# A change to a kernel

A Trainium2 kernel in Tile. Each change is traced through the code before it is run; then its result is given, and at the end why.

## The inputs

From the reference program:

~~~python
D_MODEL = 2048
BATCH = 1
SEQ = 256
DEPTH = 1
DEC_BATCH = 8
DEC_SEQ = 4
PAST_LEN = 2048
PAGE_SIZE = 128
LRU_WIDTH = D_MODEL // 2
LRU_BLOCKS = 8
LRU_BS = LRU_WIDTH // LRU_BLOCKS
LRU_C = 8.0
CONV_W = 4
GLA_HEADS = 4
GLA_DK = D_MODEL // 4 // GLA_HEADS
GLA_DV = D_MODEL // 2 // GLA_HEADS
GLA_RANK = 16
GLA_TAU = 16.0
GLA_CHUNK = 64
MLSTM_HEADS = 4
MLSTM_WIDTH = D_MODEL // 2
MLSTM_DH = MLSTM_WIDTH // MLSTM_HEADS
MLSTM_QKV_BS = 4
MLSTM_NB = MLSTM_WIDTH // MLSTM_QKV_BS
MLSTM_CHUNK = 64
D_FF = 4 * D_MODEL
N_BRANCH = 3
EPS = 1e-6
SPLIT_SIZES = (LRU_WIDTH, GLA_HEADS * GLA_DK, GLA_HEADS * GLA_DK, GLA_HEADS * GLA_DV, GLA_RANK,
               GLA_HEADS * GLA_DV, MLSTM_WIDTH, MLSTM_WIDTH, 2 * MLSTM_HEADS, N_BRANCH * D_MODEL)
D_IN = (LRU_WIDTH + 2 * GLA_HEADS * GLA_DK + 2 * GLA_HEADS * GLA_DV + GLA_RANK
        + 2 * MLSTM_WIDTH + 2 * MLSTM_HEADS + N_BRANCH * D_MODEL)
kernel_name = 'hybrid_rglru_gla_mlstm_decoder_step'
~~~

The reference program's inputs, by name, type and shape:

~~~text
x_prompt: float32 [1, 256, 2048]
x_sample: float32 [8, 4, 2048]
c_prompt: float32 [1, 2048]
c_sample: float32 [8, 2048]
state_lru_h: float32 [1, 8, 1024]
state_lru_conv: float32 [1, 8, 3, 1024]
state_gla: float32 [1, 8, 4, 128, 256]
state_mlstm_C: float32 [1, 8, 4, 256, 256]
state_mlstm_n: float32 [1, 8, 4, 256]
state_mlstm_m: float32 [1, 8, 4]
state_mlstm_conv: float32 [1, 8, 3, 1024]
w_ada: float32 [1, 2048, 12288]
b_ada: float32 [1, 12288]
g_norm1: float32 [1, 2048]
g_norm2: float32 [1, 2048]
w_in: float32 [1, 2048, 12312]
lru_conv_w: float32 [1, 4, 1024]
lru_conv_b: float32 [1, 1024]
lru_w_a: float32 [1, 8, 128, 128]
lru_b_a: float32 [1, 1024]
lru_w_x: float32 [1, 8, 128, 128]
lru_b_x: float32 [1, 1024]
lru_lam: float32 [1, 1024]
gla_w_g2: float32 [1, 16, 512]
gla_b_g: float32 [1, 512]
gla_g_norm: float32 [1, 256]
ml_conv_w: float32 [1, 4, 1024]
ml_conv_b: float32 [1, 1024]
ml_w_q: float32 [1, 256, 4, 4]
ml_w_k: float32 [1, 256, 4, 4]
ml_w_v: float32 [1, 256, 4, 4]
ml_b_if: float32 [1, 8]
ml_g_norm: float32 [1, 256]
w_br_lru: float32 [1, 1024, 2048]
w_br_gla: float32 [1, 1024, 2048]
w_br_ml: float32 [1, 1024, 2048]
w_out: float32 [1, 2048, 2048]
w_ff1: float32 [1, 2048, 8192]
w_ff2: float32 [1, 8192, 2048]
g_final: float32 [2048]
~~~

## The kernel

This version passes the check below. Parts that the changes do not touch are left out, as marked.

~~~python
import math
from contextlib import ExitStack, contextmanager, nullcontext
import concourse.bass as bass
import concourse.tile as tile
from concourse import mybir
from concourse._compat import with_exitstack
F32 = mybir.dt.float32
F32R = mybir.dt.float32r
AF = mybir.ActivationFunctionType
ALU = mybir.AluOpType
AX = mybir.AxisListType
P = 128
D = 2048
KT = D // P
NP = 256
NB = 8
TS = 4
NS = NB * TS
N = NP + NS
# ... lines 20 to 31 left out
def _offsets(spec):
    off, at = {}, 0
# ... lines 34 to 39 left out
B_LRU, B_Q, B_GATE, B_MX, B_MO, B_MG = 0, 2, 6, 8, 10, 12
@with_exitstack
def trunk(ctx, tc, io):
    nc = tc.nc
    PSUM = bass.MemoryType.PSUM
    V, S, G, T, Q = nc.vector, nc.scalar, nc.gpsimd, nc.tensor, nc.sync
    cp = ctx.enter_context(tc.tile_pool(name="cp", bufs=1))
    big = ctx.enter_context(tc.tile_pool(name="big", bufs=1))
    wp = ctx.enter_context(tc.tile_pool(name="wp", bufs=3))
    sp = ctx.enter_context(tc.tile_pool(name="sp", bufs=2))
    pm = ctx.enter_context(tc.tile_pool(name="pm", bufs=4, space=PSUM))
    px = ctx.enter_context(tc.tile_pool(name="px", bufs=2, space=PSUM))
    pi = ctx.enter_context(tc.tile_pool(name="pi", bufs=1, space=PSUM))
    pa = ctx.enter_context(tc.tile_pool(name="pa", bufs=1, space=PSUM))
    ring = ctx.enter_context(tc.tile_pool(name="ring", bufs=1))
# ... lines 55 to 59 left out
    def slot(i, dt=F32):
        shape = [P, 2, 8, N] if dt == F16 else [P, 8, N]
        return big.tile(shape, dt, tag=f"s{i}", name=nm(f"s{i}"))
    def flat(t):
        return t.rearrange("p a n -> p (a n)")
# ... lines 65 to 68 left out
    def sc(shape, tag, bufs=2):
# ... lines 70 to 72 left out
    first = 144
# ... lines 74 to 77 left out
    def Pm(n):
        a, w = POFF[n]
        return par[:, a:a + w]
    ident, eye = C("ident"), C("eye")
    ones = cp.tile([P, P], F32, tag="ones", name="ones")
# ... lines 83 to 95 left out
        def f(h):
            T.matmul(p[:, 0:w], ident[:, 32 * h:32 * h + 1].to_broadcast([P, P]), r[:, 0:w], start=True, stop=True)
        return f
    at = {"raw": (None,), "hi": (None,), "lo": (None,), "n": 0}
    bufs = {"raw": 3, "hi": 3, "lo": 3}
# ... lines 101 to 106 left out
            return sp.tile([P, 1028], dt, tag="st", name=nm("st"), bufs=2)[:, 0:1024]
# ... lines 108 to 110 left out
        return [weight_tile(n) for n in ("raw", "hi", "lo")]
    def stream(w, blk, act, kt, evac, g0=0, width=512, ahead=True, k0=0, kg=2, behind=None, banks=None):
        nm_t = width // P
        pss = banks or [pm.tile([P, 512], F32, tag="mm", name=nm("mm")) for _ in range(nm_t)]
        for g in range(k0 // kg, kt // kg):
            with tc.high_priority() if ahead else nullcontext():
                raw, hi, lo = (t.rearrange("p (k m) -> p k m", k=kg) for t in weight_tiles())
# ... lines 118 to 120 left out
                    pace["lo"] = V.tensor_tensor(out=lo, in0=raw, in1=hi.bitcast(F32), op=ALU.subtract)
            def part(m, kk, i):
                k = kg * g + kk
                ps, ms = pss[m][:, :N], slice(m * P, (m + 1) * P)
# ... lines 125 to 135 left out
            if behind and g == 1:
                for m in range(nm_t):
                    for kk in range(kg):
                        for i in range(2):
                            with tc.issue_after(pace["last"].ins):
                                part(m, kk, i)
            for m in range(nm_t):
                for kk in range(kg):
                    for i in range(2 if behind and g == 1 else 0, 3):
                        part(m, kk, i)
                if g == kt // kg - 1:
                    with tc.high_priority():
                        evac(m, pss[m][:, :N])
            yield
    def power_of_two(p, n, of, keep=None):
        q, t, u = (of[:, i:i + 1] for i in (4, 5, 6))
        V.tensor_reduce(out=q, in_=p[:, 0:n], axis=AX.X, op=ALU.add)
        if keep is not None:
# ... lines 154 to 158 left out
    def rows_total(of, n, p=None):
        p = misc() if p is None else p
        T.matmul(p[:, 0:n], words(ones, 1, BF16), words(of[:, 0:n], 1, BF16), start=True, stop=True)
# ... lines 162 to 164 left out
    def in_order():
        traced = nc.cur_bb.bb.instructions
        n = len(traced)
        yield
        for i in traced[n:]:
            if i.engine in queued:
                tc.add_manual_dep(i, queued[i.engine].name, mybir.DependencyInfo(mybir.DependencyClass.NoSync, mybir.DependencyReason.DATA),
                                  reason="in_order")
            if i.engine in (mybir.EngineType.PE, mybir.EngineType.Activation, mybir.EngineType.DVE):
                queued[i.engine] = i
    taken = {"n": 0, "of": 0}
    def bank():
        taken["n"] += 1
        return longp() if taken["of"] and taken["n"] % taken["of"] == 0 else pm.tile([P, 512], F32, tag="mm", name=nm("mm"))
    class Block:
        def __init__(self, w, blk, width, g0=0, by_act=(0, 2), branch=None):
            self.w, self.blk, self.g0, self.by_act, self.branch = w, blk, g0, by_act, branch
            self.nm_t, self.kg = width // P, 1024 // width
# ... lines 183 to 189 stand in the diff
        def scale(self):
            self.t, self.u = power_of_two(self.p, 4, self.of, None if self.branch is None else self.of[:, 0:1])
            if self.branch in pipe["sums"]:
                self.weigh()
        def weigh(self):
            z = pipe["sums"]["z"]
            V.scalar_tensor_tensor(z, self.of[:, 0:1], pipe["sums"][self.branch], z, ALU.mult, ALU.add)
# ... lines 197 to 203 stand in the diff
        def start(self, act, back, factor):
            if self.branch is not None:
                self.weigh()
            self.c = self.of[:, 7:8]
            V.scalar_tensor_tensor(self.c, self.t, factor, back, ALU.mult, ALU.mult)
            self.act = act
            self.ps = [bank() for _ in range(self.nm_t)]
        def multiply(self, g, hi, lo, ms, kks):
            hi, lo = (t_.rearrange("p (k m) -> p k m", k=self.kg) for t_ in (hi, lo))
            for m in ms:
                for kk in kks:
                    k = self.kg * g + kk
                    xh, xl = self.act(k)
                    for i, (a, x) in enumerate(((hi, xh), (hi, xl), (lo, xh))):
                        pace["last"] = T.matmul(self.ps[m][:, :N], a[:, kk, m * P:(m + 1) * P], x, start=k == 0 and i == 0,
                                                stop=k == 4 * self.kg - 1 and i == 2)
    pipe = {"blocks": [], "places": [], "raws": {}, "pairs": {}, "fetched": 0, "scanned": 0, "converted": 0, "totals": 0, "at": 0,
            "scan": 12, "total": 8, "now": None, "first": None, "before": {}, "after": {}, "sums": {}, "once": (), "when": {}}
    def pipe_fetch():
        while pipe["places"] and pipe["fetched"] < 4 * len(pipe["blocks"]):
            i = pipe["fetched"]
# ... lines 225 to 231 stand in the diff
            i = pipe["scanned"]
            pipe["blocks"][i // 4].scan(i % 4, pipe["raws"][i])
            pipe["scanned"] += 1
    def pipe_total(to):
        while pipe["totals"] < min(to + 1, len(pipe["blocks"])) and pipe["scanned"] >= 4 * pipe["totals"] + 4:
            pipe["blocks"][pipe["totals"]].total()
            pipe["totals"] += 1
    def pipe_convert(to):
        to = min(to, 4 * pipe["totals"] - 1, pipe["converted"] + 1)
        while pipe["converted"] <= to:
            i = pipe["converted"]
            b, g = pipe["blocks"][i // 4], i % 4
            if g == 0:
                b.scale()
            tag = ("uh", "hi", "lo")[i % 3]
            t = (wp if i % 3 else sp).tile([P, 2048], F16, tag=tag, name=nm("pair"), bufs=3)
            pipe["pairs"][i] = t[:, 0:1024], t[:, 1024:2048]
            raw = pipe["raws"].pop(i)
            b.convert(g, raw, *pipe["pairs"][i])
            if i not in pipe["once"]:
                pipe["places"].append(raw)
            pipe["converted"] += 1
            pipe_fetch()
# ... lines 255 to 261 stand in the diff
                with in_order():
                    with ahead():
                        for f in pipe["before"].pop(s, ()):
                            f()
                        if g == 0:
                            b.start(act, back() if callable(back) else back, factor)
                            pipe["now"] = b if pipe["total"] == 8 else None
                            if pre:
                                pre(b.c)
# ... lines 271 to 284 stand in the diff
                    del pipe["pairs"][s]
                    if pipe["first"]:
                        while pipe["first"] and pipe["when"].get(4 * pipe["totals"] + 3, s) <= s - 2 and 4 * pipe["totals"] - 8 <= s:
                            pipe_total(pipe["totals"])
                    elif not pipe["now"]:
                        pipe_total((s + pipe["total"]) // 4)
                    for f in pipe["after"].pop(s, ()):
# ... lines 292 to 298 stand in the diff
        for _ in gen:
            if pace["every"]:
                if pace["n"] >= 0:
                    step(pace["every"][pace["n"] % len(pace["every"])])
# ... lines 303 to 309 stand in the diff
    side = []
    def beside(g):
        side.append(g)
        return g
    def finish(g):
        while g in side:
            if next(g, side) is side:
                side.remove(g)
    ct, th9 = (t288()[:, 0:KT * 9].rearrange("p (k c) -> p k c", k=KT) for _ in range(2))
    Q.dma_start(ct, io["ct"])
    S.activation(th9, ct, AF.Tanh, scale=0.5)
    V.scalar_tensor_tensor(th9, th9, 1.0, ct, ALU.add, ALU.mult)
    silc = cp.tile([P, KT * 9 + 23], F32, tag="silc", name="silc")
    V.memset(silc[:, KT * 9:], 0.0)
    V.tensor_scalar(silc[:, 0:KT * 9].rearrange("p (k c) -> p k c", k=KT), th9, 0.5, None, ALU.mult)
    def words(a, i, dt):
        return a.bitcast(dt).rearrange("p (a two) -> p a two", two=2)[:, :, i]
    mod = cp.tile([P, 6, KT, 9], F32, tag="mod", name="mod")
    modf = mod.rearrange("p j k c -> p (j k c)")
    bada = Pm("bada").rearrange("p (j k) -> p j k", j=6)
    def by_feature(ps, h, n):
        t = t288()[:, 0:n]
        V.transpose(t, ps[:, 256 * h:256 * h + n])
        return t.rearrange("p (m c) -> p m c", c=32)
    slots = {"ids": (None,), "n": 1, "queue": Q}
    halves_of = []
    def raw_tile():
        i = slots["ids"][slots["n"] % len(slots["ids"])]
        slots["n"] += 1
        if i is None:
            return [ring.tile([P, 2048], F32, tag="ag", name=nm("ag"))]
        if i == "xh":
            halves_of.append(0)
            g = 2 * (len(halves_of) % 2)
            return [flat(big.tile([P, 4, N], F32, tag=f"xh{g + j}", name=nm("xc")))[:, 0:1024] for j in range(2)]
        if i == "st":
            return [sp.tile([P, 1028], F32, tag="st", name=nm("st"), bufs=2)[:, 0:1024] for _ in range(2)]
        if i == "uh":
            return [sp.tile([P, 2048], F16, tag="uh", name=nm("uh"), bufs=3).bitcast(F32) for _ in range(2)]
        return [flat(slot(i))[:, 0:2048]]
    def cond_product(name, load, each, cols, stat, finish, kt=KT):
        acc_ = []
        def products(raw, q):
            if not acc_:
                acc_.append(pa.tile([P, 512], F32, tag="pa", name=nm("pa")))
            ps = acc_[0]
# ... lines 356 to 379 left out
    def ada_finish(kind, n=8):
        def finish(h, pv):
# ... lines 382 to 384 left out
            if kind in (SC1, SC2):
                gg = Pm("g1" if kind == SC1 else "g2")
                V.scalar_tensor_tensor(o, o, 1.0, gg[:, r].unsqueeze(2).to_broadcast([P, n, 9]), ALU.add, ALU.mult)
        return finish
    wada = {k: io["wada"][i] for i, k in enumerate((GT1, SH2, SC2, GT2))}
    def silu_c(k):
        return silc[:, 9 * k:9 * k + 32]
    def ada(kind):
        def load(raw, k):
            if len(raw) == 2:
                for h in range(2):
                    slots["queue"].dma_start(raw[h], wada[kind][h, k])
            else:
                slots["queue"].dma_start(raw[0].rearrange("p (h m) -> p h m", h=2), wada[kind][:, k].rearrange("h p m -> p h m"))
        return cond_product(kind, load, 1, 2048, silu_c, ada_finish(kind))
    def ada_half(name, kind, h):
        def load(raw, q):
            for i, r in enumerate(raw):
                n = 2 // len(raw)
                a = 2 * q + n * i
                slots["queue"].dma_start(r.rearrange("p (k m) -> p k m", k=n), wada[kind][h, a:a + n].rearrange("k p m -> p k m"))
        return cond_product(name, load, 2, 1024, silu_c, lambda _, pv: ada_finish(kind)(h, pv))
    def ada_quarter(kind, h):
        def load(raw, q):
            n = 2048 // len(raw)
            for i, r in enumerate(raw):
                Q.dma_start(r, io["wq"][int(kind == SH1), h, q, :, n * i:n * i + n])
        return cond_product(f"{'sh' if kind == SH1 else 'sc'}{h}", load, 4, 512, silu_c, lambda _, pv: ada_finish(kind, 4)(h, pv))
    def shift_product(name, dst, base, each, step):
        nb = 2 * len(dst)
        def load(raw, q):
            for i in range(each):
                k = each * q + i
                w = io["win"][base:base + nb, k // 2, :, 512 * (k % 2):512 * (k % 2) + 512]
                Q.dma_start(raw[0][:, 512 * nb * i:512 * nb * (i + 1)].rearrange("p (b m) -> p b m", b=nb), w.rearrange("b p m -> p b m"))
        def add(d, o, last):
# ... lines 421 to 427 stand in the diff
        def end(h, pv):
            o = sc([P, 8, 9], "cor")
            V.tensor_copy(o, pv[:, :, 0:9])
            shifts.append(beside(add(dst[h], o, shifts[-1] if shifts else None)))
        return cond_product(name, load, each, 512 * nb, lambda k: modf[:, (SH1 * KT + k) * 9:(SH1 * KT + k) * 9 + 32], end, 4)
    done = set()
    held = []
    shifts = []
    def units():
        yield from ada_quarter(SC1, 0)
        for h in range(1, 4):
            yield from ada_quarter(SC1, h)
            yield from ada_quarter(SH1, h)
        yield from ada_quarter(SH1, 0)
        yield from shift_product("corb", (lx,), B_LRU, 2, 2)
        yield from shift_product("cora", (qk, vv), B_Q, 1, 1)
        yield from ada(GT1)
        for h in range(2):
            yield from ada_half(f"sj{h}", SH2, h)
        for h in range(2):
            yield from ada_half(f"sm{h}", SC2, h)
        for h in range(2):
            yield from ada_half(f"gt{h}", GT2, h)
    left = units()
    also = {}
    def load_one():
        u = next(left, None)
        if u:
            held.append((u[0], u[1](), u[2], u[3]))
    late = []
    def evaluate():
        while late:
            late.pop()()
    def visit(n=99):
        evaluate()
        for _ in range(min(n, len(held))):
            name, raw, products, end = held.pop(0)
            products(raw)
            if end:
                done.add(name)
                if name == "gt0":
                    late.append(end)
                else:
                    end()
    def step(cs):
        for c in cs:
            if c == "L":
                load_one()
            elif c == "E":
                evaluate()
            elif c in "VF":
                with tc.high_priority(), tc.issue_after(pace["last"].ins):
                    visit(4 if c == "F" else 99)
            elif c in also:
# ... lines 482 to 487 left out
            visit(len(names) - names[::-1].index(n) if n in names else 99)
    def sumsq(ps, x, k, s):
        if k == 0:
            S.activation(s, x, AF.Square)
            return
        sq = t288()
# ... lines 494 to 506 stand in the diff
        pace["sq"] = S.activation(sq, x, AF.Square)
        if 0 < k < KT - 4:
            G.tensor_tensor(out=s, in0=s, in1=sq, op=ALU.add)
        else:
            pair.append(sq)
        if k == KT - 1:
            with tc.issue_after(pace["last"].ins):
                for i, q in enumerate(pair):
                    T.matmul(ps[:, :N], ones, q, start=i == 0, stop=i == 4)
# ... lines 516 to 524 left out
    def rstd_of(ps):
        return inv_sqrt(row("lf"), ps[:, :N], bias=eps, scale=1.0 / D)
    def smp(a):
        return a[..., NP:N].rearrange("p k (b t) -> p k b t", b=NB)
    def split(dst_h, dst_l, src):
        n = src.shape[1]
        step = 2 if len(src.shape) == 3 else n
        for a in range(0, n, step):
            r = slice(a, min(a + step, n))
            S.activation(dst_h[:, r], src[:, r], AF.Copy)
# ... lines 535 to 542 left out
    xl = [big.tile([P, n, N], F32R, tag=f"xl{i}", name=nm("xl")) for i, n in enumerate((9, 7))]
# ... lines 544 to 546 left out
    ps = longp()
# ... lines 548 to 553 left out
        def f(m, p):
            S.copy(dst[:, base + m, :], p)
        return f
    slots.update(ids=(3, 4, 5, 6, 7, None, "st", "uh"), n=0)
    for u in range(4):
        load_one()
    for u in range(4):
        for k in range(2 * u, min(2 * u + 2, 4)):
            sq = t288()
# ... lines 563 to 573 left out
    def samples(x, r, kind, op, V=V):
        xs, h = x[:, :, NP:N], pair_in(xh, r.start)[:, :, NP:N]
        V.tensor_tensor(out=smp(x), in0=smp(x), in1=mod[:, kind, r, 1:9].unsqueeze(3).to_broadcast([P, 2, NB, TS]), op=op)
# ... lines 577 to 581 left out
        return V.tensor_tensor(out=low(r.start, 2)[:, :, NP:N], in0=xs, in1=h.bitcast(F32), op=ALU.subtract)
    def scale(k, order=None):
# ... lines 584 to 587 left out
        def now(e):
# ... lines 589 to 609 left out
        V.tensor_tensor(out=x[:, :, NP:N], in0=x[:, :, NP:N], in1=rs[:, NP:N].unsqueeze(1).to_broadcast([P, 2, NS]), op=ALU.mult)
# ... lines 611 to 640 left out
        V.tensor_tensor(out=smp(x), in0=smp(x), in1=sh_u[:, r, 1:9].unsqueeze(3).to_broadcast([P, 2, NB, TS]), op=ALU.add)
        V.tensor_copy(h, xs)
        V.tensor_tensor(out=x16[0][:, r, 1, NP:N], in0=xs, in1=h, op=ALU.subtract)
# ... lines 644 to 670 left out
        def f(m, p):
            d = dst[:, base + m, :]
            V.tensor_tensor(out=d, in0=d, in1=p, op=ALU.add)
# ... lines 674 to 681 left out
    def norm_part():
        for k in range(2 * len(sums) + 4, 2 * len(sums) + 6):
            sq = ssq if k == 4 else t288()
# ... lines 685 to 720 left out
    also.update(X=more_x, N=norm_part)
# ... lines 722 to 725 left out
    def conv_tile(x, y, w, b, m):
        S.activation(y[:, m, 0:NP], x[:, m, 0:NP], AF.Identity, bias=b[:, m:m + 1], scale=w[:, m, 3:4])
# ... lines 728 to 730 left out
    def conv(x, y, w, b, state, cout, scr, tiles=range(8)):
        w = w.rearrange("p (k j) -> p k j", k=8)
        f = flat(scr)
# ... lines 734 to 753 left out
            conv_tile(x, y, w, b, m)
            yield
    def lru():
        while not shifts or shifts[0] in side:
            yield
        def log_sigmoid():
            lam = Pm("lam")
# ... lines 761 to 787 stand in the diff
        for m in range(4):
            conv_tile(lx, uc, Pm("lcw").rearrange("p (k j) -> p k j", k=8), Pm("lcb"), m)
            yield
            next(rest, None)
            yield
        hb, ls2, ls4 = res
# ... lines 794 to 796 left out
        wa = flat(wax)[:, 0:1024].rearrange("p (n d) -> p n d", n=8)
        wx = flat(wax)[:, 1024:2048].rearrange("p (n d) -> p n d", n=8)
        G.dma_start(flat(wax)[:, 0:2048], io["lruw"])
        yield from conv(lx, uc, Pm("lcw"), Pm("lcb"), "lst", "o_lconv", slot(1), range(4, 8))
        thr, thi, tt = slot(5), slot(0), slot(1)
        aa = thr
        ps = {}
        for n in range(8 + 2):
            if n >= 2:
                i = n - 2
                for j, t in ((0, thr), (1, thi)):
                    S.activation(t[:, i, :], ps.pop((i, j))[:, :N], AF.Tanh, bias=hb[:, j, i:i + 1], scale=0.5)
                S.activation(tt[:, i, :], thr[:, i, :], AF.Tanh, bias=ls2[:, i:i + 1], scale=ls2[:, i:i + 1])
                S.activation(aa[:, i, :], thr[:, i, :], AF.Exp, bias=ls4[:, i:i + 1], scale=ls4[:, i:i + 1])
            if n < 8:
                for j, w in ((0, wa), (1, wx)):
                    ps[n, j] = misc()
                    T.matmul(ps[n, j][:, :N], w[:, n, :], uc[:, n, :], start=True, stop=True)
# ... lines 815 to 825 left out
        st = sc([P, 8, NB], "lh0", 1)
        V.tensor_tensor(out=st, in0=aa[:, :, NP:N:TS], in1=Pm("h0").rearrange("p (k b) -> p k b", k=8), op=ALU.mult)
        V.tensor_tensor(out=thi[:, :, NP:N:TS], in0=thi[:, :, NP:N:TS], in1=st, op=ALU.add)
# ... lines 829 to 831 left out
        for h in range(8):
            r = slice(h * N, (h + 1) * N)
            V.tensor_tensor_scan(flat(hh)[:, r], flat(aa)[:, r], flat(thi)[:, r], 0.0, ALU.mult, ALU.add)
# ... lines 835 to 837 left out
        G.tensor_copy(ho[:, :, 0:1], hh[:, :, NP - 1:NP])
        G.tensor_copy(ho[:, :, 1:9], hh[:, :, NP + 3:N:TS])
        G.dma_start(io["o_lh"], ho)
        yield from measured(ylru, hh, slot(0, F16), "lam0", 0)
    ready_ = []
    def branches():
# ... lines 844 to 850 stand in the diff
        y16 = dst
        for h in range(4):
            S.activation(pipe["junk"][:, 0:2 * N], flat(src[:, 2 * h:2 * h + 2]), AF.Square, accum_out=of[:, h:h + 1])
            if h == 1:
                yield
        yield
        p = rows_total(of, 4)
        yield
        t, u = power_of_two(p, 4, of, of[:, 0:1])
        V.tensor_scalar(of[:, 0:1], of[:, 0:1], 16.0, None, ALU.mult)
        if branch == 0:
            z.append(sc([P, 8], "lam3", 1))
            V.memset(z[0], 0.0)
            pipe["sums"]["z"] = z[0][:, 0:1]
        pipe["sums"][branch] = of[:, 0:1]
        for h in range(4):
            r = slice(2 * h, 2 * h + 2)
            S.activation(y16[:, 0, r], src[:, r], AF.Copy, scale=u)
# ... lines 869 to 877 left out
    for w, first_, n in ((io["win2"], 0, 4),):
        pipe["blocks"] += [Block(w, first_ + i, 256) for i in range(n)]
    def branch_blocks(br, w):
        gates_of = [[Block(io["win2"], 2 * (B_MG - B_GATE + 4 * br + b) + i, 256) for i in range(2)] for b in range(4)]
        outs = [Block(io[w], b, 512, branch=br) for b in range(4)]
        if br == 0:
            pipe["blocks"] += [*sum(gates_of, []), *outs]
        else:
            for g, o in zip(gates_of, outs):
                pipe["blocks"] += [*g, o]
    branch_blocks(0, "wbl")
    pipe["blocks"] += [Block(io["win2"], 2 * (B_MX - B_GATE) + i, 256) for i in range(4)]
    branch_blocks(1, "wbg")
    pipe["blocks"] += [Block(io["win2"], 2 * (B_MO - B_GATE) + i, 256) for i in range(4)]
    branch_blocks(2, "wbm")
    pipe["blocks"] += [Block(io["wout"], i, 256) for i in range(8)]
    for hb in range(9):
        if hb < 8:
            pipe["blocks"] += [Block(io["wf1"], 4 * hb + i, 256, by_act=(0,)) for i in range(4)]
        if hb:
            pipe["blocks"] += [Block(io["wf2"], i, 512, g0=4 * (hb - 1), by_act=(0, 2, 3)) for i in range(4)]
    xlw, wsum = [], []
    wn_of = sc([P, 8], "sums", 6)
    def pipe_begin():
        assert len(last16) == 1
        xlw.append(big.tile([P, 9 * N], F32, tag="xl0", name=nm("xw")))
        pipe["junk"] = xlw[0][:, 2048:2560].bitcast(BF16)
        once = [sp.tile([P, 2048], F16, tag="uh", name=nm("uh"), bufs=3).bitcast(F32) for _ in range(2)]
        pipe["once"] = (2, 3)
        pipe["places"] += [xlw[0][:, 0:1024], xlw[0][:, 1024:2048], *once]
        with in_order(), ahead():
            pipe_fetch()
# ... lines 910 to 916 stand in the diff
            S.activation(pipe["junk"][:, 0:512], wn_[:, 0:512], AF.Square, accum_out=wn_of[:, 0:1])
            rows_total(wn_of, 1, p[:, 400:401])
            pipe_convert(0)
    blocks = [(B_Q, qk, 0), (B_Q + 1, qk, 4), (B_Q + 2, vv, 0), (B_Q + 3, vv, 4), (B_LRU, lx, 0), (B_LRU + 1, lx, 4)]
    every(". X X X NL NL NNL NNLF LL L LF L L L LF L L L LF L L L L FL L L L . FL L L L . FL L ZL FL L L . V" + 8 * " .")
    also.update(Z=lambda: slots.update(ids=(5, 6, None, 7), n=0))
    beside(finals())
    halves_ = beside(halves16())
    for q in range(4):
        for i, (b, dst, base) in enumerate(blocks if q < 3 else blocks[4:] + blocks[:4]):
# ... lines 927 to 931 left out
            banks = [misc(), misc()] + [pm.tile([P, 512], F32, tag="mm", name=nm("mm")) for _ in range(2)] if i % 2 else None
# ... lines 933 to 935 left out
            if q == 3 and i == 1:
                lru_ = beside(branches())
                wn_ = sp.tile([P, 1028], F32, tag="st", name=nm("st"), bufs=2)
                Q.dma_start(wn_[:, 0:512], io["wsm"])
    drain("cora")
    visit()
    every("")
    slots.update(queue=G)
    hselr = cp.tile([P, 4], F32R, tag="hselr", name="hselr")
    with tc.issue_after(pace["hi"].ins):
        S.activation(hselr, C("hsel"), AF.Copy)
# ... lines 947 to 953 stand in the diff
        pipe_fetch()
        pipe_convert(3)
        pipe_convert(3)
        pipe_scan(7)
    def narrow_parts():
        wt, wu = power_of_two(wsum[0][:, 400:401], 1, wn_of)
        V.tensor_tensor(out=wn_of[:, 7:8], in0=wt, in1=back1(), op=ALU.mult)
        S.activation(wnh, wn_[:, 0:512], AF.Copy, scale=wu)
        V.scalar_tensor_tensor(wnl, wn_[:, 0:512], wu, wnh, ALU.mult, ALU.subtract)
    sm = cp.tile([P, N], F32, tag="sm", name="sm")
    def narrow():
        p = wsum[0]
        for i in range(4):
            for n, (a, b) in enumerate(((wnh, 0), (wnh, 1), (wnl, 0))):
                for j in range(4):
                    k = 4 * i + j
                    T.matmul(p[32 * j:32 * j + 32, :N], a[:, 32 * k:32 * k + 32], act_x(k)[b], start=i == 0 and n == 0, stop=i == 3 and n == 2)
        S.activation(sm, p[:, :N], AF.Copy, scale=wn_of[:, 7:8])
    sg = slot(2)
    def gate_silu(m, p, c):
        z, th = t288(), t288()
# ... lines 975 to 982 stand in the diff
    def softlog(dst, p, bias, tmp):
        S.activation(tmp, p, AF.Abs, bias=bias)
        V.tensor_scalar(dst, p, bias, 0.0, ALU.add, ALU.min)
    def by_sequence(qm, q):
        G.memset(qm, 0.0)
        G.tensor_copy(qm.rearrange("p n (b j) -> p n b j", b=NB)[:, :, :, 0:TS], q)
# ... lines 989 to 994 left out
        V.tensor_tensor(out=dst, in0=src.unsqueeze(1).to_broadcast([P, 4, NS]), in1=C("head").unsqueeze(2).to_broadcast([P, 4, NS]), op=ALU.mult)
# ... lines 996 to 1005 left out
    def rounded(dst, src):
        S.activation(dst[0], src, AF.Copy)
        V.tensor_tensor(out=dst[1], in0=src, in1=dst[0].bitcast(F32), op=ALU.subtract)
        return dst
    K_LO, V_LO = ((32, 64), (96, 128)), ((64, 128),)
    def spread(vx, v, half):
        for b in range(4 * half, 4 * half + 4):
            S.activation(vx[:, b], v.bitcast(F32), AF.Copy, scale=C("bcol")[:, b:b + 1])
    def steps(at):
        for s in range(max(at) + 1):
            for f in at.get(s, ()):
                f()
            yield
    def squares(dst, o):
        t = t288(), t288()
        for e in range(2):
            S.activation(t[e], o[:, e], AF.Square)
        V.tensor_tensor(out=dst, in0=t[0], in1=t[1], op=ALU.add)
# ... lines 1024 to 1030 left out
        V.tensor_tensor(out=t[:, 1], in0=r, in1=t[:, 0].bitcast(F32), op=ALU.subtract)
# ... lines 1032 to 1037 left out
        V.tensor_tensor(out=z[:, a], in0=z[:, a], in1=p[:, :N].unsqueeze(1).to_broadcast([P, 2, N]), op=ALU.mult)
# ... lines 1039 to 1044 left out
    def gla():
# ... lines 1046 to 1061 left out
        V.tensor_tensor(out=g_cs[:, 0:4], in0=g_cs[:, 0:4], in1=ee[:, 0:4], op=ALU.subtract)
# ... lines 1063 to 1072 left out
        V.tensor_tensor(out=dp, in0=csp[:, :, :, 63:64].to_broadcast([P, 4, 4, 64]), in1=csp, op=ALU.subtract)
        css, ds_ = smp(cs), smp(d_)
        V.tensor_tensor(out=ds_, in0=css[:, :, :, 3:4].to_broadcast([P, 4, NB, TS]), in1=css, op=ALU.subtract)
# ... lines 1076 to 1083 left out
        S.activation(d_, d_, AF.Exp, scale=TAU)
        kd = kk_[:, 0:4, :]
        V.tensor_tensor(out=kd, in0=ke, in1=d_, op=ALU.mult)
        yield
        V.tensor_tensor(out=ke, in0=ke, in1=ee[:, 4:8], op=ALU.mult)
# ... lines 1089 to 1110 left out
        V.tensor_tensor(out=asb, in0=p[:, P:P + NS], in1=C("slo"), op=ALU.max)
# ... lines 1112 to 1141 left out
        for h in range(5):
            if h < 4:
                st = sp.tile([P, 1028], F32, tag="st", name=nm("st"), bufs=2)[:, 0:1024].rearrange("p (c e) -> p c e", c=4)
# ... lines 1145 to 1176 left out
        sq = [bb[:, h * N:h * N + N] for h in range(4)]
# ... lines 1178 to 1180 left out
        tiles, vxs, pos = {}, {}, {}
        def first():
# ... lines 1183 to 1187 left out
            tiles[n] = sp.tile([P, 1028], F32, tag="st", name=nm("st"), bufs=2)
            G.dma_start(tiles[n][:, 0:1024], io["gla"][n])
# ... lines 1190 to 1222 left out
        at = {}
# ... lines 1224 to 1266 left out
                gt = ring.tile([P, 2048], F32, tag="ag", name=nm("ag"))[:, 0:4 * N].rearrange("p (k n) -> p k n", k=4)
# ... lines 1268 to 1309 left out
    slots.update(ids=(None, 7), n=0)
# ... lines 1311 to 1327 left out
        S.activation(rt, rt, AF.Exp, scale=-1.0)
        S.activation(rt, rt, AF.Ln, bias=1.0)
        yield
        V.tensor_tensor(out=lf, in0=lf, in1=rt, op=ALU.subtract)
        V.tensor_tensor_scan(gc, one, lf, 0.0, ALU.mult, ALU.add)
        yield
        V.tensor_tensor(out=ar, in0=ar, in1=gc, op=ALU.subtract)
# ... lines 1335 to 1338 left out
        V.tensor_tensor(out=rt[:, NP:N:TS], in0=ar[:, NP:N:TS], in1=m0, op=ALU.max)
# ... lines 1340 to 1342 left out
        V.tensor_tensor(out=gm, in0=gc, in1=mr, op=ALU.add)
# ... lines 1344 to 1349 left out
        S.activation(xr, gm, AF.Exp, scale=-1.0)
# ... lines 1351 to 1354 left out
        V.tensor_tensor(out=bt(rt[:, NP:N]), in0=bt(ar[:, NP:N]), in1=mrs[:, :, 3:4].to_broadcast([P, NB, TS]), op=ALU.subtract)
# ... lines 1356 to 1359 left out
        V.tensor_tensor(out=bt(srow[:, 2, :]), in0=m0.unsqueeze(2).to_broadcast([P, NB, TS]), in1=mrs, op=ALU.subtract)
# ... lines 1361 to 1365 left out
        V.tensor_tensor(out=srow, in0=srow, in1=eye.unsqueeze(1).to_broadcast([P, 3, NS]), op=ALU.mult)
        scol = sc([P, 3], "scol", 1)
        V.tensor_reduce(out=scol, in_=srow, axis=AX.X, op=ALU.add)
        csm = sc([P, 4, NB], "csm", 1)
        V.tensor_tensor(out=csm, in0=csr.unsqueeze(1).to_broadcast([P, 4, NB]), in1=C("hsel").unsqueeze(2).to_broadcast([P, 4, NB]), op=ALU.mult)
# ... lines 1371 to 1381 left out
        gates_.update(mr=mr, xr=xr, scol=scol, csb=csb, col=col)
# ... lines 1383 to 1388 left out
    def mlstm():
# ... lines 1390 to 1403 left out
        V.tensor_tensor(out=w4, in0=Pm("wk4").rearrange("p (n c d) -> p n c d", n=8, c=4),
                        in1=Pm("wq").rearrange("p (n d) -> p n d", n=8).unsqueeze(2).to_broadcast([P, 8, 4, 4]), op=ALU.mult)
        V.tensor_reduce(out=wqk, in_=w4, axis=AX.X, op=ALU.add)
# ... lines 1407 to 1469 left out
        S.activation(psb, psb, AF.Exp, scale=-1.0)
        V.tensor_tensor(out=psb, in0=psb, in1=C("smask"), op=ALU.mult)
# ... lines 1472 to 1485 left out
        V.tensor_tensor(out=qt.rearrange("p (h i) -> p h i", h=4), in0=p[:, 0:256].rearrange("p (h i) -> p h i", h=4),
                        in1=cib.unsqueeze(2).to_broadcast([P, 4, 2 * NS]), op=ALU.mult)
        V.transpose(e0[:, 2048:2304], qt)
        V.tensor_tensor(out=psb, in0=psb, in1=pc[:, 0:NS], op=ALU.mult)
# ... lines 1490 to 1513 left out
                cst = sp.tile([P, 1028], F32, tag="st", name=nm("st"), bufs=2)
# ... lines 1515 to 1544 left out
        V.tensor_tensor(out=vn, in0=C("head").unsqueeze(2).to_broadcast([P, 4, NB]), in1=C("bcol").unsqueeze(1).to_broadcast([P, 4, NB]), op=ALU.mult)
# ... lines 1546 to 1549 left out
        s9 = flat(slot(9))
        mn = sc([P, 2], "gn5", 1)
        V.tensor_scalar(mn, Pm("mn"), 0.5, None, ALU.mult)
        sq = [row(n) for n in ("ar", "mr", "rt", "rr")]
        rs = []
        tiles, vxs, pos = {}, {}, {}
# ... lines 1556 to 1565 left out
            tiles[n] = sp.tile([P, 1028], F32, tag="st", name=nm("st"), bufs=2) if i < 2 else s9[:, 1028 * (i - 2):1028 * (i - 1)]
# ... lines 1567 to 1589 left out
        def update(n):
            h, q = n // 4, n % 4
            s4 = tiles[n].rearrange("p (b d e) -> p b d e", b=2, d=2)
            for i in range(2):
                b = 2 * q + i
                pu = misc().rearrange("p (d e) -> p d e", d=2)
                for d in range(2):
                    T.matmul(pu[:, d], kp[:, h, d * P:(d + 1) * P], vxs[h][:, b, :], start=True, stop=True)
                for d in range(2):
                    s = s4[:, i, d, 0:256]
                    V.scalar_tensor_tensor(s, s, csb[:, h, b:b + 1], pu[:, d], ALU.mult, ALU.add)
                s = s4[:, i, :, 256]
                V.scalar_tensor_tensor(s, s, csb[:, h, b:b + 1], pnb[:, h, :, b], ALU.mult, ALU.add)
# ... lines 1603 to 1615 left out
        at = {}
        def do(s, f, *a):
            at.setdefault(s, []).append(lambda: f(*a))
        def pair(k):
# ... lines 1620 to 1643 left out
        def last():
# ... lines 1645 to 1668 left out
    slots.update(ids=(None,), n=0, queue=Q)
# ... lines 1670 to 1674 left out
    slots.update(ids=(None, "st", 5), n=0)
# ... lines 1676 to 1678 left out
    slots.update(ids=("xh", "xh", 8, 9, None, "st", 6, 7, "xh", "xh", 8, 9, 2, 3, None, "st"), n=0)
# ... lines 1680 to 1691 left out
        V.tensor_tensor(out=t.rearrange("p (b t) -> p b t", b=NB), in0=z[:, NP:N].rearrange("p (b t) -> p b t", b=NB),
                        in1=mod[:, kind, k, 1:9].unsqueeze(2).to_broadcast(bc), op=ALU.mult)
# ... lines 1694 to 1747 left out
    def hidden_rows(hb):
        of = hof[hb % 2]
        S.activation(of[:, 8:16], of[:, 8:16], AF.Square, accum_out=of[:, 0:1])
    def hidden_total(hb):
        tail["p"] = misc()
        T.matmul(tail["p"][:, 0:1], ones, hof[hb % 2][:, 0:1], start=True, stop=True)
    def hidden_part(hb, i):
        if i == 0:
            hback[hb] = power_of_two(tail["p"], 1, hof[hb % 2])
        r = slice(2 * i, 2 * i + 2)
        hi, lo = (hx[hb % 2][:, j, r] for j in range(2))
        S.activation(hi, h[:, r], AF.Copy, scale=hback[hb][1])
        V.scalar_tensor_tensor(lo, h[:, r], hback[hb][1], hi, ALU.mult, ALU.subtract)
    def ev_1(hb):
        def ev(i, p, c):
            r = t288()
            S.activation(r, p, AF.Relu, scale=c)
            S.activation(h[:, i, :], r, AF.Square, accum_out=hof[hb % 2][:, 8 + i:9 + i])
# ... lines 1766 to 1771 left out
    def ev_2(hb):
        def ev(k, p, c):
            a = facc[k // 8][:, k % 8, :]
            if hb == 0:
                S.activation(a, p, AF.Copy, scale=c)
                return
            x = x2[k // 8][:, k % 8, :]
            if hb < 7:
                V.scalar_tensor_tensor(a, p, c, a, ALU.mult, ALU.add)
                if hb == 6:
# ... lines 1782 to 1785 left out
                V.tensor_scalar(g, g, c, None, ALU.mult)
            resid(x, p, GT2, k)
            sumsq_last(tail["pss"], x, k, tail["ssum"])
            if k < KT - 4:
                S.activation(x, x, AF.Copy, scale=Pm("gf")[:, k:k + 1])
        return ev
# ... lines 1792 to 1798 stand in the diff
    for i in range(4):
        pipe["before"][s0 + i] = [lambda k=k: second_norm(k) for k in range(4 * i, 4 * i + 4)]
    slots.update(ids=(9, None, "st"), n=0)
    every("E L . . L . . L . . . . . . . . . . . . . . . . . . . . . . . . . . . . . . . . . . . . . V . .")
    for hb in range(9):
        if hb < 8:
            run(feed(4, lambda k: (y16[k // 4][:, 0, k % 4, :], y16[k // 4][:, 1, k % 4, :]), ev_1(hb), xback, by_k=hb == 0))
            s = pipe["at"]
            at_ = pipe["after"]
            hidden_rows(hb)
            at_.setdefault(s, []).append(lambda hb=hb: hidden_total(hb))
            for i in range(4):
                at_.setdefault(s + 1 + 2 * i, []).append(lambda hb=hb, i=i: hidden_part(hb, i))
        if hb == 1:
            facc.extend((slot(6), slot(7)))
        if hb == 7:
            drain("gt1")
        if hb == 8:
            tail.update(pss=pa.tile([P, 512], F32, tag="pa", name=nm("pa")), ssum=row("gc"))
        if hb:
            x = hx[(hb - 1) % 2]
            run(feed(4, lambda k, x=x: (x[:, 0, k, :], x[:, 1, k, :]), ev_2(hb - 1), lambda hb=hb: hback[hb - 1][0]))
    with tc.issue_after(pace["sq"].ins):
        for k in range(12, 14):
            x = x2[1][:, k - 8, :]
            S.activation(x, x, AF.Copy, scale=Pm("gf")[:, k:k + 1])
    rs = rstd_of(tail["pss"])
    for i, (a, b) in enumerate(((0, 1), (1, 3), (3, 6), (6, 8), (8, 11), (11, 14), (14, 16))):
        t = x2[a // 8][:, a % 8:(b - 1) % 8 + 1, :]
        with tc.high_priority():
            if b <= 14:
                V.tensor_tensor(out=t, in0=t, in1=rs.unsqueeze(1).to_broadcast([P, b - a, N]), op=ALU.mult)
            else:
                for k in range(a, b):
                    x = x2[1][:, k - 8, :]
                    V.scalar_tensor_tensor(x, x, Pm("gf")[:, k:k + 1], rs, ALU.mult, ALU.mult)
            (Q, S)[i % 2].dma_start(io["o_y"][:, a:b, :], t)
OUTS = {"o_y": (P, KT, N), "o_lh": (P, 8, 9), "o_lconv": (P, 8, 27), "o_mconv": (P, 8, 27), "o_gla_p": (P, 4, 256),
# ... lines 1837 to 1857 left out
def kernel(**inputs):
# ... lines 1859 to 1870 left out
    def flat(v):
        return v.reshape(v.shape[0], -1)
# ... lines 1873 to 1931 left out
~~~

## The check

Each version is built for the chip and then run in the instruction-level simulator with its race detector on. The run must end, and the outputs must be finite and agree with the reference within bounds. A version can fail by a data race, a semaphore race, a deadlock, NaN or inf, wrong values, a read of memory that it has not written, or a refusal by the build. The simulator fills memory that was never written with NaN and refuses most reads of bytes that still belong to an earlier tile. Tile gives a tile its slot at its first write; tiles of one tag take their slots in the order in which the code first writes them, while other ready work may be reordered; a deadlock over slots is found when the kernel is built.

## Change 1, to the kernel above

~~~diff
--- before.py
+++ after.py
@@ -183,7 +183,9 @@
         def scan(self, g, raw):
             if g == 0:
                 self.of = sc([P, 8], "sums", 6)
-            pace["hi"] = S.activation(pipe["junk"], raw, AF.Square, accum_out=self.of[:, g:g + 1])
+            if pace["scan"]:
+                pace["hi"] = pace["scan"]
+            pace["scan"] = S.activation(pipe["junk"], raw, AF.Square, accum_out=self.of[:, g:g + 1])
         def total(self):
             p = pipe["first"].pop(0) if pipe["first"] else pipe["now"].ps[-1][:, N:N + 4] if pipe["now"] else None
             self.p = rows_total(self.of, 4, p)
@@ -197,7 +199,7 @@
             self.branch = None
         def convert(self, g, raw, hi, lo):
             if g in self.by_act:
-                pace["hi"] = S.activation(hi, raw, AF.Copy, scale=self.u)
+                pace["scan"] = S.activation(hi, raw, AF.Copy, scale=self.u)
             else:
                 V.tensor_scalar(hi, raw, self.u, None, ALU.mult)
             pace["lo"] = V.scalar_tensor_tensor(lo, raw, self.u, hi, ALU.mult, ALU.subtract)
@@ -225,7 +227,7 @@
             b, raw = pipe["blocks"][i // 4], pipe["places"].pop(0)
             Q.dma_start(raw, b.w[b.blk, b.g0 + i % 4])
             pipe["raws"][i] = raw
-            pipe["when"][i] = pipe["at"] if i > 8 else -2
+            pipe["when"][i] = pipe["at"] if i > 14 else i // 4 - 1
             pipe["fetched"] += 1
     def pipe_scan(to):
         while pipe["scanned"] <= to and pipe["scanned"] < pipe["fetched"]:
@@ -255,7 +257,33 @@
     def ahead():
         return tc.high_priority(offset=1000000)
     def feed(count, act, evac, back, factor=1.0, pre=None, by_k=None):
-        for j in range(count):
+        if by_k:
+            s = pipe["at"]
+            two = pipe["blocks"][s // 4:s // 4 + 2]
+            for g in range(4):
+                with in_order():
+                    with ahead():
+                        for f in pipe["before"].pop(s + g, ()):
+                            f()
+                        for b in two if g == 0 else ():
+                            b.start(act, back() if callable(back) else back, factor)
+                            pipe["now"] = None
+                        pipe_convert(s + (7, 9, 10, 11)[g])
+                        pipe_scan(s + 2 * g + pipe["scan"])
+                    for kk in range(two[0].kg):
+                        for i, b in enumerate(two):
+                            b.multiply(g, *pipe["pairs"][s + 4 * i + g], range(b.nm_t), (kk,))
+                    if g == 3:
+                        with ahead():
+                            for i, b in enumerate(two):
+                                for m in range(b.nm_t):
+                                    evac(i * b.nm_t + m, b.ps[m][:, :N], b.c)
+                    for i in range(2):
+                        del pipe["pairs"][s + 4 * i + g]
+                    pipe_total((s + 2 * g + pipe["total"]) // 4)
+                pipe["at"] += 2
+                yield
+        for j in range(2 if by_k else 0, count):
             for g in range(4):
                 s = pipe["at"]
                 b = pipe["blocks"][s // 4]
@@ -271,14 +299,10 @@
                         pipe_convert(s + 7)
                         pipe_scan(s + pipe["scan"])
                     ms, kks = range(b.nm_t), range(b.kg)
-                    if by_k and j == 0:
-                        for kk in kks:
-                            b.multiply(g, *pipe["pairs"][s], ms, (kk,))
                     for m in ms:
                         if pipe["now"] and g == 0 and m == ms[-1] and not pipe["first"]:
                             pipe_total(s // 4 + 2)
-                        if not (by_k and j == 0):
-                            b.multiply(g, *pipe["pairs"][s], (m,), kks)
+                        b.multiply(g, *pipe["pairs"][s], (m,), kks)
                         if g == 3:
                             with ahead():
                                 evac(j * b.nm_t + m, b.ps[m][:, :N], b.c)
@@ -292,7 +316,7 @@
                         f()
                 pipe["at"] += 1
                 yield
-    pace = {"every": (), "n": 0, "last": None}
+    pace = {"every": (), "n": 0, "last": None, "scan": None}
     def every(p, skip=0):
         pace.update(every=p.split(), n=-skip)
     def run(gen):
@@ -303,7 +327,7 @@
                 pace["n"] += 1
             for g in list(side):
                 with tc.high_priority(), ExitStack() as behind:
-                    for e in ("last", "prod") if pipe["at"] else ("last", "lo", "hi", "prod"):
+                    for e in ("last", "lo", "hi", "prod"):
                         behind.enter_context(tc.issue_after(pace[e].ins))
                     if next(g, side) is side:
                         side.remove(g)
@@ -421,7 +445,7 @@
             while last in side:
                 yield
             for m in range(8):
-                V.tensor_scalar(d[:, m, 0:NP], d[:, m, 0:NP], o[:, m, 0:1], None, ALU.add)
+                S.activation(d[:, m, 0:NP], d[:, m, 0:NP], AF.Identity, bias=o[:, m, 0:1])
                 if m % step == step - 1:
                     yield
             G.tensor_tensor(out=smp(d), in0=smp(d), in1=o[:, :, 1:9].unsqueeze(3).to_broadcast([P, 8, NB, TS]), op=ALU.add)
@@ -494,13 +518,13 @@
         pace["sq"] = S.activation(sq, x, AF.Square)
         if k < KT - 3:
             G.tensor_tensor(out=s, in0=s, in1=sq, op=ALU.add)
-            sq = s
-        elif k == KT - 3:
-            pair.append(sq)
-        elif k == KT - 2:
-            V.tensor_tensor(out=sq, in0=sq, in1=pair.pop(), op=ALU.add)
-        if k in (KT - 4, KT - 2, KT - 1):
-            pace["sum"] = T.matmul(ps[:, :N], ones, sq, start=k == KT - 4, stop=k == KT - 1)
+            return
+        pair.append(sq)
+        if k == KT - 2:
+            V.tensor_tensor(out=sq, in0=sq, in1=pair.pop(0), op=ALU.add)
+        if k == KT - 1:
+            for i, q in enumerate((s, pair.pop(0), pair.pop(0))):
+                pace["sum"] = T.matmul(ps[:, :N], ones, q, start=i == 0, stop=i == 2)
     pair = []
     def sumsq_last(ps, x, k, s):
         sq = s if k == 0 else t288()
@@ -761,27 +785,28 @@
             e, s, z, a_ = (sc([P, 8], f"lam{i}", 1) for i in range(4))
             S.activation(e, lam, AF.Abs)
             S.activation(e, e, AF.Exp, scale=-1.0)
-            V.tensor_scalar(s, e, 2.0, None, ALU.add)
+            G.tensor_scalar(s, e, 2.0, None, ALU.add)
             V.reciprocal(s, s)
-            V.tensor_tensor(out=s, in0=s, in1=e, op=ALU.mult)
-            V.tensor_tensor(out=z, in0=s, in1=s, op=ALU.mult)
-            V.memset(a_, 1.0 / 19)
+            G.tensor_tensor(out=s, in0=s, in1=e, op=ALU.mult)
+            G.tensor_tensor(out=z, in0=s, in1=s, op=ALU.mult)
+            G.memset(a_, 1.0 / 19)
             for n in range(8, -1, -1):
-                V.tensor_tensor(out=a_, in0=a_, in1=z, op=ALU.mult)
-                V.tensor_scalar(a_, a_, 1.0 / (2 * n + 1), None, ALU.add)
+                G.tensor_tensor(out=a_, in0=a_, in1=z, op=ALU.mult)
+                G.tensor_scalar(a_, a_, 1.0 / (2 * n + 1), None, ALU.add)
                 if n in (6, 3):
                     yield
-            V.tensor_tensor(out=a_, in0=a_, in1=s, op=ALU.mult)
+            G.tensor_tensor(out=a_, in0=a_, in1=s, op=ALU.mult)
             ls = sc([P, 8], "lam4", 1)
-            V.tensor_scalar(ls, lam, 0.0, None, ALU.min)
-            V.scalar_tensor_tensor(ls, a_, -2.0, ls, ALU.mult, ALU.add)
+            G.tensor_scalar(ls, lam, 0.0, None, ALU.min)
+            G.tensor_scalar(a_, a_, -2.0, None, ALU.mult)
+            G.tensor_tensor(out=ls, in0=ls, in1=a_, op=ALU.add)
             yield
             ls2, ls4 = sc([P, 8], "lam5", 1), sc([P, 8], "lam6", 1)
-            V.tensor_scalar(ls2, ls, 2.0, None, ALU.mult)
-            V.tensor_scalar(ls4, ls, 4.0, None, ALU.mult)
+            G.tensor_scalar(ls2, ls, 2.0, None, ALU.mult)
+            G.tensor_scalar(ls4, ls, 4.0, None, ALU.mult)
             hb = sc([P, 2, 8], "hb", 1)
-            V.tensor_scalar(hb[:, 0, :], Pm("ba"), 0.5, None, ALU.mult)
-            V.tensor_scalar(hb[:, 1, :], Pm("bx"), 0.5, None, ALU.mult)
+            G.tensor_scalar(hb[:, 0, :], Pm("ba"), 0.5, None, ALU.mult)
+            G.tensor_scalar(hb[:, 1, :], Pm("bx"), 0.5, None, ALU.mult)
             res.extend((hb, ls2, ls4))
         res, rest = [], log_sigmoid()
         uc = slot(4)
@@ -844,7 +869,12 @@
         yield from lru()
         while not ready_:
             yield
-        yield from gla()
+        g = gla()
+        for _ in range(7):
+            next(g)
+            next(g)
+            yield
+        yield from g
     z = []
     def measured(y, src, dst, tag, branch):
         of = sc([P, 8], tag, 1)
@@ -910,7 +940,7 @@
     def pipe_first():
         p = longp()
         wsum.append(p)
-        pipe["first"] = [p[:, N + 4 * i:N + 4 * i + 4] for i in range(6)]
+        pipe["first"] = [p[:, N + 4 * i:N + 4 * i + 4] for i in range(8)]
         with in_order(), ahead():
             pipe_scan(3)
             pipe_total(0)
@@ -947,7 +977,9 @@
     halve_rest(3, last16.pop())
     xlw.append(big.tile([P, 2048], F32, tag="xl1", name=nm("xw")))
     raw3 = [wp.tile([P, 1024], F32, tag="raw", name=nm("raw"), bufs=3) for _ in range(3)]
-    pipe["places"] += [*raw3, xlw[1][:, 0:1024], xlw[1][:, 1024:2048]]
+    spare = [t[:, 1024 * i:1024 * i + 1024] for t in (flat(slot(6)), flat(slot(7))) for i in range(2)]
+    pipe["once"] = (2, 3, 9, 10, 11, 12)
+    pipe["places"][0:0] = [*raw3, xlw[1][:, 0:1024], xlw[1][:, 1024:2048], *spare]
     w16 = wn_.bitcast(F16)
     wnh, wnl = (w16[:, 1024 + 512 * i:1536 + 512 * i] for i in range(2))
     with in_order(), ahead():
@@ -975,8 +1007,8 @@
         S.activation(z, p, AF.Copy, scale=c)
         S.activation(th, z, AF.Tanh, scale=0.5)
         V.scalar_tensor_tensor(sg[:, m, :], th, 1.0, z, ALU.add, ALU.mult)
-    every("L L L L V . . .")
-    slots.update(ids=(6, 7, "st", None), n=0)
+    every("L . V . . .")
+    slots.update(ids=(None,), n=0)
     pipe["after"][7] = [narrow]
     pipe["before"][2] = [narrow_parts]
     run(feed(4, act_x, gate_silu, back1))
@@ -1792,7 +1824,7 @@
     big8, big3 = flat(slot(8)), flat(slot(3))
     pipe["places"] += [t[:, 1024 * i:1024 * i + 1024] for t in (big8, big3) for i in range(2)]
     pipe.update(scan=14, total=10, now=None)
-    taken["of"] = 5
+    taken.update(of=5, n=0)
     scaled(3)
     rs = rstd_of(pss)
     s0 = pipe["at"]
~~~

### Trace

1. The hunks in order.
   - `scan` and `convert`: `pace["hi"]` now trails one scan behind, through `pace["scan"]`.
   - `pipe_fetch`: `when` becomes `i // 4 - 1` for i ≤ 14.
   - `feed`: a `by_k` branch runs two blocks together, using four PSUM banks and two pairs per trip.
   - `run`: the four `issue_after` anchors are always used.
   - shift `add`: VectorE becomes ScalarE.
   - `sumsq`: the three matmuls gather at k = 15.
   - `log_sigmoid`: moves to GpSimd.
   - `branches`: gla is stepped twice for seven trips.
   - `pipe_first`: eight total columns instead of six.
   - Fetch places: four halves of `slot(6)` and `slot(7)` are added, with `pipe["once"] = (2, 3, 9, 10, 11, 12)`.
   - `gate_silu` run: ring ids become `(None,)`.
   - `taken`: n is reset to 0.

2. `pace["scan"]` starts as None. The first scan skips the copy, so `hi` keeps the value set by the streaming code, which the printed `tc.issue_after(pace["hi"].ins)` also relies on. These are ordering edges to earlier instructions only, so they point backwards. Closed.

3. Shift add: `S.activation(d.., AF.Identity, bias=o[:, m, 0:1])` computes in + bias with a [P,1] operand, which the Trainium skill's ScalarE page gives as `func(scale * in + bias)`. In place with the same shape, so the value is unchanged.

4. `log_sigmoid` on GpSimd: every operand comes from `sc` or `Pm`, which are small parameter tiles; no PSUM bank is named. `-2·a_ + min(lam, 0)` is the same value split in two. `V.reciprocal` remains on VectorE, and Tile adds the cross-engine waits. Closed.

5. `sumsq`: at k = 13 sq is appended. At k = 14 sq is appended, then `pair.pop(0)` removes sq13 and sq14 becomes sq13 + sq14. At k = 15 sq is appended, and the loop takes s, `pair[0]` (the sum) and `pair[1]` (sq15). Squares 0 to 12 are in s, so every square is counted once, with start at i = 0 and stop at i = 2. Closed.

6. `by_k` feed at hb = 0: with s the index, `two` holds two 256-wide blocks, nm_t = 2 and kg = 4. `taken` was reset with of = 5, so banks 1 to 4 come from `pm`, which has bufs = 4. Can the nine pair tiles (three tags by three) overrun? Trip g = 0 converts to s+7, so eight are live. Trip 1 converts up to s+9, whose slot is that of s, last read in trip 0. Trip 2 converts s+10, the slot of s+4, read in trip 0. Trip 3 converts s+11, the slot of s+5, read in trip 1. `pipe["at"]` advances 2 × 4 = 8, and the j loop resumes at 2. Closed.

7. `pipe_first`: columns N + 4·7 + 4 = 288 + 32 = 320, below column 400 used by the narrow total, and inside 512. Closed.

8. Fetch places: which index lands in which buffer? `pipe_begin` pushes four places, `xlw[0]` first half, `xlw[0]` second half and two uh tiles, and `pipe_fetch` drains all four: i = 0 to 3, fetched = 4, places empty.

9. `pipe_first` then runs `pipe_scan(3)`, `pipe_total(0)` and `pipe_convert(0)`. In the latter, `to = min(0, 4*1 - 1, 0 + 1) = 0`, so pair 0 converts. 0 is not in `once`, so `pipe["places"].append(raw)` returns the `xlw[0]` first half, and the `pipe_fetch()` that ends the loop body takes it at once: i = 4, fetched = 5, places empty again.

10. Does `pipe_first` run before the new places? Its call is in a left-out line. Had it not run, totals would be 0, `pipe_convert(3)` would clamp `to` at -1, and `pipe["pairs"][0]` would be absent at the first `feed` trip; no printed line between calls it. So it precedes them, and fetched = 5 at the insertion.

11. `pipe["places"][0:0] = [*raw3, xl1a, xl1b, *spare]` inserts nine into an empty list. `pipe_fetch()` then gives:
    - i = 5, 6, 7: raw3
    - i = 8, 9: the halves of `xlw[1]`
    - i = 10, 11: the halves of `slot(6)`
    - i = 12, 13: the halves of `slot(7)`

    The indices in `once` are 9, 10, 11 and 12. So index 9 retires the second half of `xlw[1]`, and index 13, the second half of `slot(7)`, is not in `once`.

12. When pair 13 converts, `pipe["places"].append(raw)` returns the `slot(7)` half. The next `pipe_fetch` sends a later block there. There are seven rotating places, so that tile receives about every seventh fetch from then on. Nothing printed removes a place afterwards; later lines only add `big8` and `big3`.

13. Does another tile of tag s7 get written meanwhile? `slots.update(ids=(None, 7), n=0)` makes `raw_tile` take `slot(7)` for later condition weights, and `facc.extend((slot(6), slot(7)))` at hb = 1 takes it again, written by `ev_2` with hb = 0. The `big` pool has bufs = 1, so each new s7 tile needs the spare tile released, and a release depends on all accessors of the old tile.

14. Those accessors include DMAs, ScalarE scans and converts for wf1 and wf2 blocks traced after the `facc` write. The `facc` copies `S.activation(a, p, AF.Copy, scale=c)` sit under `in_order()` on ScalarE, ahead of the later scans of the same place, which are also ScalarE and under `in_order()`. The copy waits for the release, the release waits for the later scan, and the scan is ordered behind the copy. That is a cycle on any schedule, and it would be met earlier still if a condition weight lands in s7.

15. The halves of `slot(6)`, indices 10 and 11, are retired, so s6 frees normally; retiring half of `xlw[1]` only idles it. `when` is read only at indices 7, 11, 15 and so on.

16. The gla stepping has its body left out. It only changes issue pacing, and nothing printed shows a fault.

17. Weighing: the arithmetic, banks and pair slots close. The `once` indices miss the spare places by one, so a live fetch place stays in tag s7 while later code asks for that single slot. The forecast is a slot deadlock found when the kernel is built. The remaining doubt lies in the left-out call line of `pipe_first`.

Verdict before the run: it deadlocks (chance of passing: 17 in 100).

### Result

The version deadlocked.

~~~text
DeadlockException: Deadlock detected!
Tile s9_542_4423 (needed by I-4431, InstMemset from kernel.py::1019) is waiting for a slot of tag 's9' of pool 'big' (bufs=1); all of that tag's slots are held by s9_23_201.
Tile s7_475_3633 (needed by I-3634, InstDMACopy from kernel.py::422) is waiting for a slot of tag 's7' of pool 'big' (bufs=1); all of that tag's slots are held by s7_387_2780.
Tile ag_505_4051 (needed by I-4052, InstDMACopy from kernel.py::422) is waiting for a slot of tag 'ag' of pool 'ring' (bufs=1); all of that tag's slots are held by ag_486_3817.
Tile s3_506_4053 (needed by I-4056, InstDMACopy from kernel.py::1080) is waiting for a slot of tag 's3' of pool 'big' (bufs=1); all of that tag's slots are held by s3_479_3714.
Tile mm_557_4578 (needed by I-4586, InstMatmult from kernel.py::220) is waiting for a slot of tag 'mm' of pool 'pm' (bufs=4); all of that tag's slots are held by mm_518_4188, mm_519_4189, mm_538_4390, mm_539_4391.
If the tiles on a line above must be live at the same time, raise bufs= for their tag or give some of them another tag.
  line 1945, in kernel: with tile.TileContext(nc, schedule_with_timeline_sim=True) as tc:
~~~

## Trying a fix

Steps 11 to 14 found this fault. The message's s7 line has `s7_475_3633`, wanted by the DMA copy I-3634, waiting for `s7_387_2780`, likely the spare tile. A repair must retire indices 10 to 13 and keep index 9 rotating; only the `once` tuple decides that.

~~~diff
--- before.py
+++ after.py
@@ -979,5 +979,5 @@
     raw3 = [wp.tile([P, 1024], F32, tag="raw", name=nm("raw"), bufs=3) for _ in range(3)]
     spare = [t[:, 1024 * i:1024 * i + 1024] for t in (flat(slot(6)), flat(slot(7))) for i in range(2)]
-    pipe["once"] = (2, 3, 9, 10, 11, 12)
+    pipe["once"] = (2, 3, 10, 11, 12, 13)
     pipe["places"][0:0] = [*raw3, xlw[1][:, 0:1024], xlw[1][:, 1024:2048], *spare]
     w16 = wn_.bitcast(F16)
~~~

After pair 13 converts, neither half of `slot(6)` or `slot(7)` returns to `pipe["places"]`, so both tiles can be released before the condition weights and `facc` ask for them. Seven places still rotate, now with both halves of `xlw[1]`, as in the passing kernel, so no fetch runs short. The s9, ag, s3 and mm lines are taken as downstream of s7. A second slot cycle in the left-out gla body, or a later fault in the new `by_k` branch, remains possible; passing is more likely. Chance of passing: 76 in 100.

The patched version passed the check.

The run confirms that the build orders the version with indices 10 to 13 retired and that its outputs pass; it was not run on a chip. The patch cures the fault and gives up nothing of the change. The cause's "only the `once` tuple decides that" is too strong: the order of the nine places inserted by `pipe["places"][0:0]` decides it too. The try's "likely" link to the spare tile and its reading of the other tags as downstream rest on left-out lines. The other hunks ran together, so none is proven alone.

## Why change 1 failed

`pipe["once"]` names fetch numbers, not buffers, so it is right only while it agrees with the number of fetches made before the insertion and with the order of `pipe["places"]`. The rule comes from `if i not in pipe["once"]`. The change lists 9 to 12, but the borrowed halves are fetches 10 to 13, so the second half of `slot(7)` goes back into `pipe["places"]` when pair 13 converts, and later fetches keep using its tile. In Tile a release depends on all accessors, and `big` has bufs=1, so the next tile of tag s7 finds no slot. Before the change `(2, 3)` named fetches that `pipe_begin` drew from its own list, and no half of `slot(6)` or `slot(7)` was a fetch place.

On a chip. The build stops while the instructions are being ordered, so no program exists and nothing reaches a chip.

The trace in hindsight. The forecast was right. Steps 8 to 12 decided it, and they hold: five fetches are out at the insertion, and index 13 stays in rotation. Step 14 built its cycle on the `facc` copies and called it a cycle on any schedule, while the only s7 waiter printed is a DMA; that fits the weight-load route which step 13 named and step 14 mentioned last. The message does not print the chain that closes the cycle. Step 10 inferred the place of the `pipe_first` call, which stands in a left-out line, and the pass with one tuple changed supports its count. Step 16 rested on a hidden body. The patched version passed with the other hunks in place, which settles the doubts about pairs, banks and totals for the simulator.

To carry over. Where a change retires borrowed buffers by fetch number, replay every fetch, including those hidden inside a convert helper, up to the insertion, and check that each borrowed half falls on a listed number, since one left in rotation holds its whole single-slot tag.
